# A change to a kernel

A Trainium2 kernel in Tile for eight cores. Each change is traced through the code before it is run; then its result is given, and at the end why.

## The inputs

From the reference program:

~~~python
D_MODEL = 1024
BATCH = 1
SEQ = 2048
DEPTH = 1
HEAD_DIM = 64
CONV_WIDTH = D_MODEL // 2
CONV_GROUPS = CONV_WIDTH // HEAD_DIM
CONV_K = 3
LRU_WIDTH = D_MODEL
LRU_HEADS = LRU_WIDTH // HEAD_DIM
LRU_CONV_K = 4
LRU_C = 8.0
MIX_WIDTH = CONV_WIDTH + LRU_WIDTH
IN_COLS = 3 * CONV_WIDTH + 2 * LRU_WIDTH
D_FF = 4 * D_MODEL
EPS = 1e-6
kernel_name = "hymba_style_shortconv_rglru_block"
_drawn_inputs = setup_float32
def setup_float32(seed: int = 0) -> dict:
    key = jax.random.key(0)
    ks = jax.random.split(key, 20)
    L = DEPTH
    nrm = jax.random.normal
    x = nrm(ks[0], (BATCH, SEQ, D_MODEL), jnp.float32)
    norm_mix_g = 1.0 + 0.02 * nrm(ks[1], (L, D_MODEL), jnp.float32)
    w_in = nrm(ks[2], (L, D_MODEL, IN_COLS), jnp.float32) * D_MODEL ** -0.5
    conv_w = nrm(ks[3], (L, CONV_K, CONV_WIDTH), jnp.float32) * CONV_K ** -0.5
    rnn_conv_w = nrm(ks[4], (L, LRU_CONV_K, LRU_WIDTH), jnp.float32) * LRU_CONV_K ** -0.5
    rnn_conv_b = 0.01 * nrm(ks[5], (L, LRU_WIDTH), jnp.float32)
    w_a = nrm(ks[6], (L, LRU_HEADS, HEAD_DIM, HEAD_DIM), jnp.float32) * HEAD_DIM ** -0.5
    b_a = 0.01 * nrm(ks[7], (L, LRU_WIDTH), jnp.float32)
    w_x = nrm(ks[8], (L, LRU_HEADS, HEAD_DIM, HEAD_DIM), jnp.float32) * HEAD_DIM ** -0.5
    b_x = 0.01 * nrm(ks[9], (L, LRU_WIDTH), jnp.float32)
    a_c = jax.random.uniform(ks[10], (L, LRU_WIDTH), jnp.float32, 0.9, 0.999)
    s = a_c ** (1.0 / LRU_C)
    lru_lambda = jnp.log(s) - jnp.log1p(-s)
    g_norm_conv = 1.0 + 0.02 * nrm(ks[11], (L, CONV_WIDTH), jnp.float32)
    g_norm_rnn = 1.0 + 0.02 * nrm(ks[12], (L, LRU_WIDTH), jnp.float32)
    w_out = nrm(ks[13], (L, MIX_WIDTH, D_MODEL), jnp.float32) * MIX_WIDTH ** -0.5
    norm_mlp_g = 1.0 + 0.02 * nrm(ks[14], (L, D_MODEL), jnp.float32)
    w_mlp_in = nrm(ks[15], (L, D_MODEL, D_FF), jnp.float32) * D_MODEL ** -0.5
    w_mlp_out = nrm(ks[16], (L, D_FF, D_MODEL), jnp.float32) * D_FF ** -0.5
    final_norm_g = 1.0 + 0.02 * nrm(ks[17], (D_MODEL,), jnp.float32)
    return {"x": x, "norm_mix_g": norm_mix_g, "w_in": w_in, "conv_w": conv_w,
            "rnn_conv_w": rnn_conv_w, "rnn_conv_b": rnn_conv_b,
            "w_a": w_a, "b_a": b_a, "w_x": w_x, "b_x": b_x,
            "lru_lambda": lru_lambda, "g_norm_conv": g_norm_conv,
            "g_norm_rnn": g_norm_rnn, "w_out": w_out, "norm_mlp_g": norm_mlp_g,
            "w_mlp_in": w_mlp_in, "w_mlp_out": w_mlp_out,
            "final_norm_g": final_norm_g}
def setup_float32(seed=0):
    import zlib
    import numpy as np
    out = dict(_drawn_inputs(seed))
    spreads = {}
    factors = {'b_a': 28.086,
     'b_x': 21.869,
     'g_norm_conv': 82.129,
     'g_norm_rnn': 62.939,
     'norm_mlp_g': 13.776,
     'final_norm_g': 23.358}
    for name, (base, spread) in spreads.items():
        noise = np.random.default_rng([zlib.crc32(name.encode()), seed]).standard_normal(out[name].shape)
        drawn = base * np.exp(spread * noise) if base else spread * noise
        out[name] = __import__('jax').numpy.asarray(drawn.astype(out[name].dtype))
    for name, factor in factors.items():
        out[name] = (out[name] * factor).astype(out[name].dtype)
    return out
def setup_inputs():
    return {k: jnp.asarray(v).astype(jnp.bfloat16) for k, v in setup_float32(0).items()}
~~~

## The kernel

This version passes the check below.

~~~python
import numpy as np
from concourse import bass, mybir
from concourse.libnrt import (
    PhysicalAddress,
    get_dma_mask_from_physical,
    logical_to_physical_core_id,
)
from concourse.masks import make_identity
F32 = mybir.dt.float32
BF16 = mybir.dt.bfloat16
ACT = mybir.ActivationFunctionType
ALU = mybir.AluOpType
AX = mybir.AxisListType
ENG = mybir.EngineType
D = 1024
T = 256
H = 4
EPS = 1e-6
ALL = [list(range(8))]
NC_A = 6
LNEXP = "natural_log_exp_and_others"
def input_shard_spec():
    return {}
def _core_table():
    t = np.zeros((8, 17, 129), np.float32)
    for core in range(8):
        t[core, :, 128] = float(core > 0)
        for c in range(8):
            blk = t[core, :, c * 16:(c + 1) * 16]
            for k in range(8):
                blk[k, k] = float(0 < c < core)
                blk[8 + k, 8 + k] = float(c < core)
                blk[16, k] = float(c > 0 and c >= core)
    return t
def _send_plan(arm):
    rank = arm.logical % 8
    first = arm.logical - rank
    phys = [logical_to_physical_core_id(first + r, arm.node_id_4 & 1, trn_type="TRN2") for r in range(8)]
    assert phys[rank] % 128 == arm.pa.phys % 128
    masks = [get_dma_mask_from_physical(p, phys[0]) for p in phys]
    return rank, phys[0], [[e for e in range(16) if m >> e & 1] for m in masks]
def kernel(tc, ins, outs):
    nc = tc.nc
    x = ins["x"][0]
    out = outs[0][0]
    w_in = ins["w_in"][0].rearrange("(k p) c -> p k c", p=128)
    w_out = ins["w_out"][0].rearrange("(k p) c -> p k c", p=128)
    w_m1 = ins["w_mlp_in"][0].rearrange("(k p) c -> p k c", p=128)
    w_m2 = ins["w_mlp_out"][0].rearrange("(k p) c -> p k c", p=128)
    table = nc.inline_tensor(_core_table(), name="core_table")
    with (
        tc.sbuf_pool(name="wts", bufs=20) as wpool,
        tc.sbuf_pool(name="const", bufs=1) as cpool,
        tc.sbuf_pool(name="work", bufs=2) as pool,
        tc.psum_pool(name="ps", bufs=8) as pp,
        tc.manual_schedule(engines={ENG.PE, ENG.Activation, ENG.DVE}),
    ):
        def bank(name):
            return pp.tile([128, 512], F32, tag="ps", name=name)
        nc.scalar.preload_act_table_set(LNEXP)
        pid = nc.sync.partition_id()
        xh = cpool.tile([H, D], BF16, name="xh")
        xt = cpool.tile([128, 2, D], BF16, name="xt")
        nc.sync.dma_start(out=xt[:, 0, :], in_=x[bass.ds(pid * T, 128), :])
        nc.sync.dma_start(out=xh[:, :], in_=x[bass.ds((pid * T + 2048 - H) % 2048, H), :])
        nc.sync.dma_start(out=xt[:, 1, :], in_=x[bass.ds(pid * T + 128, 128), :])
        prms = [cpool.tile([128, 128], BF16, name=f"prm{i}") for i in range(2)]
        for t in prms:
            nc.vector.memset(t[:], 0.0)
        bd = {}
        for key in ("w_a", "w_x"):
            bd[key] = cpool.tile([128, 8, 128], BF16, name="bd_" + key)
            nc.vector.memset(bd[key][:], 0.0)
        identf = cpool.tile([128, 128], F32, name="identf")
        make_identity(nc, identf[:])
        row = {}
        def load_prm(eng, key, ap, g, r):
            n = ap.shape[0] * ap.shape[1] // 128
            eng.dma_start(out=prms[g][r:r + n, :], in_=ap.rearrange("a (k p) -> (a k) p", p=128))
            row[key] = g * 8 + r
            return r + n
        load_prm(nc.sync, "g_mix", ins["norm_mix_g"], 0, 0)
        r = 0
        for key, ap in (("rw", ins["rnn_conv_w"][0]), ("rb", ins["rnn_conv_b"]), ("b_a", ins["b_a"]),
                        ("b_x", ins["b_x"]), ("lam", ins["lru_lambda"]), ("cw", ins["conv_w"][0]),
                        ("g_nc", ins["g_norm_conv"]), ("g_nr", ins["g_norm_rnn"]), ("g_mlp", ins["norm_mlp_g"])):
            r = load_prm(nc.gpsimd, key, ap, 1, r)
        def load_in(c, hh):
            w = wpool.tile([128, 8, 256], BF16, tag="w", name=f"wi{c}{hh}")
            nc.sync.dma_start(out=w[:], in_=w_in[:, :, c * 512 + hh * 256:c * 512 + (hh + 1) * 256])
            return w
        wi = {(3, 0): load_in(3, 0)}
        ctab = cpool.tile([17, 129], F32, name="ctab")
        nc.sync.dma_start(out=ctab[:, :], in_=table[bass.ds(pid, 1), :, :].rearrange("o p c -> (o p) c"))
        for key in ("w_a", "w_x"):
            src = ins[key][0].rearrange("(j two) i o -> two i j o", two=2)
            nc.sync.dma_start(out=bd[key][0:64, :, 0:64], in_=src[0])
            nc.sync.dma_start(out=bd[key][64:128, :, 64:128], in_=src[1])
        for c, hh in ((3, 1), (1, 0), (4, 0), (2, 0), (0, 0), (4, 1), (1, 1), (2, 1), (0, 1),
                      (5, 0), (5, 1), (6, 0), (6, 1)):
            wi[c, hh] = load_in(c, hh)
        def load_rows(src, i, name):
            w = wpool.tile([128, 2, 1024], BF16, tag="w", name=name)
            nc.sync.dma_start(out=w[:], in_=src[:, 2 * i:2 * i + 2, :])
            return w
        wo = [load_rows(w_out, i, f"wo{i}") for i in range(6)]
        gfin = {}
        for parts, n in ((1, D), (2, 512), (4, 256)):
            gfin[parts] = cpool.tile([128, n], BF16, name=f"gfin{parts}")
            src = ins["final_norm_g"].rearrange("(h d) -> h d", h=parts)
            m = 128 // parts
            for h in range(parts):
                nc.sync.dma_start(out=gfin[parts][h * m:(h + 1) * m, :], in_=src[h:h + 1, :].broadcast_to([m, n]))
        w1 = []
        for i in range(16):
            w = wpool.tile([128, 8, 256], BF16, tag="w", name=f"w1_{i}")
            nc.sync.dma_start(out=w[:], in_=w_m1[:, :, i * 256:(i + 1) * 256])
            w1.append(w)
        w2 = [load_rows(w_m2, i, f"w2_{i}") for i in range(16)]
        xr = cpool.tile([128, 8, T], BF16, tag="d4", name="xr")
        nc.vector.memset(xr[:, 0:2, :], 0.0)
        wps = bank("warm")
        for i in range(14):
            nc.tensor.matmul(wps[:], lhsT=xr[:, 0, 0:128], rhs=xr[:, 0:2, :], start=True, stop=True)
        ones = cpool.tile([128, 128], BF16, name="ones")
        nc.vector.memset(ones[:], 1.0)
        epsc = cpool.tile([128, 1], F32, name="epsc")
        nc.vector.memset(epsc[:], EPS)
        every = cpool.tile([17, 8, 128], F32, name="every")
        nc.vector.memset(every[:], 1.0)
        junk = pool.tile([128, D], BF16, name="junk", bufs=1)
        junkv = pool.tile([128, D], BF16, tag="ob1", name="junkv", bufs=1)
        ss = cpool.tile([128, 5], F32, name="ss")
        nc.vector.memset(ss[:], 0.0)
        ident = cpool.tile([128, 128], BF16, name="ident")
        nc.vector.tensor_copy(ident[:], identf[:])
        nc.scalar.activation(junk[:, 0:512], xt[:, 0, 0:512], ACT.Square, accum_out=ss[:, 0:1])
        nc.vector.scalar_tensor_tensor(junkv[:, 512:D], xt[:, 0, 512:D], 1.0, xt[:, 0, 512:D], ALU.mult, ALU.mult, accum_out=ss[:, 3:4])
        nc.vector.scalar_tensor_tensor(junkv[0:H, :], xh[:], 1.0, xh[:], ALU.mult, ALU.mult, accum_out=ss[0:H, 2:3])
        nc.vector.tensor_add(ss[:, 0:1], ss[:, 0:1], ss[:, 3:4])
        nc.scalar.activation(junk[:], xt[:, 1, :], ACT.Square, accum_out=ss[:, 1:2])
        rs = cpool.tile([128, 3], F32, name="rs")
        nc.scalar.activation(rs[:], ss[:, 0:3], ACT.Ln, scale=1.0 / D, bias=epsc[:])
        nc.scalar.activation(rs[:], rs[:], ACT.Exp, scale=-0.5)
        diag = cpool.tile([128, 3, 128], BF16, name="diag")
        for b in range(2):
            nc.vector.tensor_scalar_mul(diag[:, b, :], identf[:], rs[:, b:b + 1])
        nc.vector.tensor_scalar(diag[0:H, 2, 0:H], identf[0:H, 0:H], rs[0:H, 2:3], ctab[0:H, 128:129], ALU.mult, ALU.mult)
        pps = pp.tile([128, 2, 128], BF16, tag="ps", name="pps")
        par = cpool.tile([128, 128], F32, name="par")
        def to_cols(g):
            nc.tensor.transpose(pps[:, g, :], prms[g][:], ident[:])
            nc.vector.tensor_copy(par[:, g * 8:8 + g * 112], pps[:, g, 0:8 + g * 104])
        def col(key, j):
            return par[:, row[key] + j:row[key] + j + 1]
        hT = cpool.tile([128, 8, H + T], BF16, tag="e4", name="hT")
        to_cols(0)
        for k in range(8):
            ps = bank("hps")
            ks = slice(k * 128, (k + 1) * 128)
            for b in range(2):
                nc.tensor.matmul(ps[:, H + b * 128:H + (b + 1) * 128], lhsT=xt[:, b, ks], rhs=diag[:, b, :], start=True, stop=True)
            nc.tensor.matmul(ps[:, 0:H], lhsT=xh[:, ks], rhs=diag[0:H, 2, 0:H], start=True, stop=True)
            if k % 2:
                nc.scalar.activation(hT[:, k, :], ps[:, 0:H + T], ACT.Copy, scale=col("g_mix", k))
            else:
                nc.vector.tensor_scalar_mul(hT[:, k, :], ps[:, 0:H + T], col("g_mix", k))
        def gemm_in(dst, colstart, lo):
            c, o = divmod(colstart, 512)
            hh, o = divmod(o, 256)
            for k in range(8):
                nc.tensor.matmul(dst, lhsT=wi[c, hh][:, k, o:o + 128], rhs=hT[:, k, lo:H + T],
                                 start=(k == 0), stop=(k == 7))
        tg = cpool.tile([128, 8, 2, T], BF16, tag="b8", name="tg")
        av = cpool.tile([128, 8, T], F32, tag="a8", name="av")
        m2 = cpool.tile([128, 8, T], BF16, tag="c4", name="m2")
        bxgg = cpool.tile([128, 16, T], BF16, tag="f8", name="bxgg")
        bx, gg = bxgg[:, 0:8, :], bxgg[:, 8:16, :]
        yg = cpool.tile([128, 8, T], BF16, tag="g8a", name="yg")
        ycc = cpool.tile([128, 8, T], BF16, tag="g8b", name="ycc")
        ycn, yc = ycc[:, 0:4, :], ycc[:, 4:8, :]
        sta = cpool.tile([128, 8], F32, name="sta")
        pay = cpool.tile([128, 16], F32, name="pay")
        y2 = cpool.tile([128, 4, T], BF16, name="y2")
        held = {}
        def taps(dst, raw, lo, cols, bias=None):
            n = len(cols)
            ts = []
            for k in range(n):
                t = pool.tile([128, T], BF16, tag=f"tap{k}", name=f"tap{k}")
                ts.append(t)
                if k == n - 1 and bias is not None:
                    nc.vector.tensor_scalar(t[:], raw[:, lo + k:lo + k + T], cols[k], bias, ALU.mult, ALU.add)
                else:
                    nc.vector.tensor_scalar_mul(t[:], raw[:, lo + k:lo + k + T], cols[k])
            if n == 4:
                nc.vector.tensor_add(ts[1][:], ts[0][:], ts[1][:])
                nc.vector.tensor_add(ts[3][:], ts[2][:], ts[3][:])
                nc.vector.tensor_add(dst, ts[1][:], ts[3][:])
            else:
                nc.vector.tensor_add(ts[1][:], ts[0][:], ts[1][:])
                nc.vector.tensor_add(dst, ts[1][:], ts[2][:])
        def tile_r(j):
            ps = bank("xrps")
            gemm_in(ps[:, 0:H + T], 1536 + j * 128, 0)
            if j == 0:
                to_cols(1)
            raw = pool.tile([128, H + T], BF16, bufs=3, name="raw")
            nc.scalar.copy(raw[:], ps[:, 0:H + T])
            taps(xr[:, j, :], raw, 1, [col("rw", 8 * k + j) for k in range(4)], col("rb", j))
        def gates(j):
            pg = bank("gps")
            nc.tensor.matmul(pg[:, 0:T], lhsT=bd["w_a"][:, j, :], rhs=xr[:, j, :], start=True, stop=True)
            nc.tensor.matmul(pg[:, T:2 * T], lhsT=bd["w_x"][:, j, :], rhs=xr[:, j, :], start=True, stop=True)
            nc.scalar.activation(tg[:, j, 0, :], pg[:, 0:T], ACT.Tanh, scale=0.5, bias=hba[:, j:j + 1], accum_out=sta[:, j:j + 1])
            nc.scalar.activation(tg[:, j, 1, :], pg[:, T:2 * T], ACT.Tanh, scale=0.5, bias=hba[:, 8 + j:9 + j])
            nc.scalar.activation(av[:, j, :], tg[:, j, 0, :], ACT.Exp, scale=nsp4[:, j:j + 1], bias=nsp4[:, j:j + 1])
            if j % 2 == 0:
                held["e2"] = pool.tile([128, 2, T], BF16, name="e2")
                held["tv"] = pool.tile([128, 2, T], BF16, name="tv")
            e2, tv = held["e2"], held["tv"]
            nc.scalar.activation(tv[:, j % 2, :], tg[:, j, 0, :], ACT.Tanh, scale=sp4[:, j:j + 1], bias=sp4[:, j:j + 1])
            nc.gpsimd.tensor_mul(e2[:, j % 2, :], av[:, j, :], av[:, j, :])
            nc.gpsimd.tensor_mul(bx[:, j, :], tg[:, j, 1, :], xr[:, j, :])
            nc.gpsimd.tensor_add(bx[:, j, :], bx[:, j, :], xr[:, j, :])
        def post2(j):
            if j % 2:
                nc.vector.scalar_tensor_tensor(m2[:, j - 1:j + 1, :], held["e2"][:], 1.0, held["tv"][:], ALU.add, ALU.mult)
        def tile_c(j):
            pc = bank("pgc")
            gemm_in(pc[:, 0:H + T], 512 + j * 128, 0)
            held["gc", j] = pool.tile([128, H + T], BF16, name="gc")
            nc.scalar.copy(held["gc", j][:], pc[:, 0:H + T])
        def tile_v(j):
            pv = bank("pv")
            gemm_in(pv[:, 0:H + T], 1024 + j * 128, 0)
            cv = pool.tile([128, H + T], BF16, name="cv")
            nc.vector.tensor_mul(cv[:], held["gc", j][:], pv[:, 0:H + T])
            held["ca", j] = pool.tile([128, T], BF16, name="ca")
            taps(held["ca", j][:], cv, 2, [col("cw", 4 * k + j) for k in range(3)])
        def tile_b(j):
            pb = bank("pgb")
            gemm_in(pb[:, 0:T], j * 128, H)
            nc.vector.tensor_mul(yc[:, j, :], held["ca", j][:], pb[:, 0:T])
        def square_c(j):
            nc.scalar.activation(y2[:, j, :], yc[:, j, :], ACT.Square)
        def tile_g(j):
            if j % 2 == 0:
                held["pg"] = bank("pgg")
            gemm_in(held["pg"][:, (j % 2) * T:(j % 2 + 1) * T], 2560 + j * 128, H)
        def gelu(j, ps):
            nc.scalar.activation(gg[:, j:j + 2, :], ps[:].rearrange("p (a t) -> p a t", a=2), ACT.Gelu_apprx_tanh)
        def scaled_gelu(j):
            nc.gpsimd.tensor_scalar_mul(ggr[:, j, :], gg[:, j, :], col("g_nr", j))
        def rstd_bcast(ps, n, name):
            rb = cpool.tile([128, T], F32, name=name)
            nc.scalar.activation(rb[:], ps, ACT.Ln, scale=1.0 / n, bias=epsc[:])
            nc.scalar.activation(rb[:], rb[:], ACT.Exp, scale=-0.5)
            return rb
        seq = "r0 r1 c0 r2 c1 r3 v0 r4 v1 r5 b0 r6 b1 r7 c2 c3 v2 v3 b2 b3".split()
        fn = {"r": tile_r, "c": tile_c, "v": tile_v, "b": tile_b}
        before, after = {}, {}
        for i, s in enumerate(seq):
            n = int(s[1])
            if s[0] == "r":
                after.setdefault(i + 3, []).append((gates, n))
                before.setdefault(i + 5, []).insert(0, (post2, n))
            if s[0] == "b":
                after.setdefault(i + 1, []).append((square_c, n))
        for i, s in enumerate(seq):
            for f, n in before.get(i, []):
                f(n)
            fn[s[0]](int(s[1]))
            if i == 0:
                sp4 = cpool.tile([128, 8], F32, name="sp4")
                nsp4 = cpool.tile([128, 8], F32, name="nsp4")
                lam = par[:, row["lam"]:row["lam"] + 8]
                sab = cpool.tile([128, 8], F32, name="sab")
                w1p = cpool.tile([128, 8], F32, name="w1p")
                wm1 = cpool.tile([128, 8], F32, name="wm1")
                lnw = cpool.tile([128, 8], F32, name="lnw")
                nc.scalar.activation(sab[:], lam, ACT.Abs)
                nc.scalar.activation(sab[:], sab[:], ACT.Exp, scale=-1.0)
                nc.vector.tensor_scalar_add(w1p[:], sab[:], 1.0)
                nc.scalar.activation(lnw[:], w1p[:], ACT.Ln)
                nc.scalar.preload_act_table(ACT.Tanh)
                small = cpool.tile([128, 8], F32, name="small")
                neg = cpool.tile([128, 8], F32, name="neg")
                hba = cpool.tile([128, 16], F32, name="hba")
                nc.vector.tensor_scalar(wm1[:], w1p[:], -1.0, 1e-30, ALU.add, ALU.max)
                nc.vector.tensor_scalar(small[:], w1p[:], 1.0, None, ALU.is_equal)
                nc.vector.tensor_scalar(neg[:], lam, -1.0, 0.0, ALU.mult, ALU.max)
                nc.vector.reciprocal(wm1[:], wm1[:])
                nc.vector.tensor_mul(small[:], small[:], sab[:])
                nc.vector.tensor_scalar_mul(hba[:], par[:, row["b_a"]:row["b_a"] + 16], 0.5)
                nc.vector.tensor_mul(lnw[:], lnw[:], wm1[:])
                nc.vector.tensor_add(neg[:], neg[:], small[:])
                nc.vector.tensor_mul(lnw[:], lnw[:], sab[:])
                nc.vector.tensor_add(sp4[:], lnw[:], neg[:])
                nc.vector.tensor_scalar_mul(sp4[:], sp4[:], 4.0)
                nc.vector.tensor_scalar_mul(nsp4[:], sp4[:], -1.0)
            for f, n in after.get(i, []):
                f(n)
            if i == 18:
                asum = cpool.tile([128, 8], F32, name="asum")
                nc.vector.scalar_tensor_tensor(asum[:], sta[:], float(T), sp4[:], ALU.add, ALU.mult)
                nc.scalar.activation(pay[:, 0:8], asum[:], ACT.Exp, scale=-1.0)
                for q in range(2):
                    nc.scalar.activation(m2[:, 4 * q:4 * q + 4, :], m2[:, 4 * q:4 * q + 4, :], ACT.Sqrt, scale=0.25)
        def bx_mul(j):
            nc.gpsimd.tensor_mul(bx[:, j, :], bx[:, j, :], m2[:, j, :])
        def local_scan(j):
            hl = pool.tile([128, T], F32, name="hl")
            nc.vector.tensor_tensor_scan(hl[:], av[:, j, :], bx[:, j, :], 0.0, ALU.mult, ALU.add)
            if j < 6:
                bx_mul(j + 2)
            nc.gpsimd.tensor_copy(pay[:, 8 + j:9 + j], hl[:, T - 1:T])
        pgg = {}
        for j in range(4):
            tile_g(j)
            pgg[j // 2] = held["pg"]
            if j == 0:
                square_c(3)
        rcps = bank("rcps")
        for j in range(4):
            nc.tensor.matmul(rcps[:, 0:T], lhsT=ones[:], rhs=y2[:, j, :], start=(j == 0), stop=(j == 3))
        rc = rstd_bcast(rcps[:, 0:T], 512, "rc")
        gelu(0, pgg[0])
        gelu(2, pgg[1])
        bx_mul(0)
        bx_mul(1)
        for j in range(8):
            local_scan(j)
        ggr = cpool.tile([128, 8, T], BF16, tag="d4", name="ggr")
        for j in range(4, 8):
            tile_g(j)
            if j == 6:
                cps = bank("cps")
                nc.tensor.transpose(cps[0:16, 0:128], pay[:], identf[:])
                mine = cpool.tile([16, 128], F32, name="mine")
                nc.vector.tensor_copy(mine[:], cps[0:16, 0:128])
            if j % 2:
                gelu(j - 1, held["pg"])
        for j in range(4):
            nc.vector.scalar_tensor_tensor(ycn[:, j, :], yc[:, j, :], col("g_nc", j), rc[:], ALU.mult, ALU.mult)
        nc.scalar.preload_act_table_set(LNEXP)
        with tc.collective(replica_groups=ALL, shared_outs=[every[0:16, :, :]], sems=1) as cc:
            (recv,) = cc.sems
            inc = cc.remote_dma_broadcast_einops(every[0:16, :, :], mine[:], remote_sem=recv, repeat="R p f -> S p R f")
            cc.wait_inc(recv, inc, acquire=[every[:]])
        for j in range(8):
            scaled_gelu(j)
        xc = cpool.tile([128, NC_A, T], BF16, name="xc")
        def conv_half(ps, d, first):
            ds_ = slice(d * 128, (d + 1) * 128)
            for b in range(2):
                nc.tensor.matmul(ps[:, b * 128:(b + 1) * 128], lhsT=xt[:, b, ds_], rhs=ident[:], start=(b == 0 and first), stop=False,
                                 skip_group_check=True)
            for k in range(4):
                nc.tensor.matmul(ps[:, 0:T], lhsT=wo[k // 2][:, k % 2, ds_], rhs=ycn[:, k, :], start=False, stop=(k == 3),
                                 skip_group_check=True)
        for d in range(NC_A):
            ps = bank("wops")
            conv_half(ps, d, True)
            nc.scalar.copy(xc[:, d, :], ps[:, 0:T])
        hin_ps = bank("hinps")
        for c in range(8):
            nc.tensor.matmul(hin_ps[:, c:128:8], lhsT=every[:, c, :], rhs=ctab[:, c * 16:(c + 1) * 16], start=True, stop=True)
        ch_ = cpool.tile([128, 64], F32, name="carH")
        nc.vector.tensor_copy(ch_[:], hin_ps[:, 64:128])
        cH = cpool.tile([128, 64], F32, name="carS")
        nc.vector.tensor_tensor_scan(cH[:], hin_ps[:, 0:64], ch_[:], 0.0, ALU.mult, ALU.add)
        accs = [bank(f"acc{i}") for i in range(4)]
        rrps = bank("rrps")
        for j in range(8):
            hs = pool.tile([128, T], BF16, bufs=3, name="hs")
            nc.vector.tensor_tensor_scan(hs[:], av[:, j, :], bx[:, j, :], cH[:, 8 * j + 7:8 * j + 8], ALU.mult, ALU.add)
            nc.vector.tensor_mul(yg[:, j, :], hs[:], ggr[:, j, :])
            yy = pool.tile([128, T], BF16, name="yy")
            (nc.vector if j >= 6 else nc.gpsimd).tensor_mul(yy[:], hs[:], gg[:, j, :])
            yq = pool.tile([128, T], BF16, name="yq")
            nc.scalar.activation(yq[:], yy[:], ACT.Square)
            def sums():
                nc.tensor.matmul(rrps[:, 0:T], lhsT=ones[:], rhs=yq[:], start=(j == 0), stop=(j == 7))
            for d in range(8):
                nc.tensor.matmul(accs[d // 2][:, (d % 2) * T:(d % 2 + 1) * T],
                                 lhsT=wo[2 + j // 2][:, j % 2, d * 128:(d + 1) * 128], rhs=yg[:, j, :],
                                 start=(j == 0 and d % 2 == 0), stop=(j == 7), skip_group_check=True)
                if j == 7 and d == 4:
                    sums()
            if j < 7:
                sums()
        rr = rstd_bcast(rrps[:, 0:T], 1024, "rr")
        x2g = cpool.tile([128, 8, T], BF16, tag="d4", name="x2g")
        x2b = cpool.tile([128, 8, T], BF16, tag="e4", name="x2b")
        late = {}
        for d in range(NC_A, 8):
            i = d - NC_A
            if i % 2 == 0:
                cb_ = bank("wops2")
            late[d] = cb_[:, (i % 2) * T:(i % 2 + 1) * T]
            conv_half(late[d], d, i % 2 == 0)
        tmps = {}
        def gated(d):
            tmps[d] = pool.tile([128, T], BF16, tag="tmp", name="tmp")
            nc.vector.tensor_mul(tmps[d][:], rr[:], accs[d // 2][:, (d % 2) * T:(d % 2 + 1) * T])
        gated(0)
        for d in range(8):
            if d < 7:
                gated(d + 1)
            nc.vector.tensor_add(x2b[:, d, :], tmps[d][:], late[d] if d in late else xc[:, d, :])
            if d == 0:
                nc.vector.tensor_scalar_mul(x2g[:, d, :], x2b[:, d, :], col("g_mlp", d))
            else:
                nc.scalar.activation(x2g[:, d, :], x2b[:, d, :], ACT.Copy, scale=col("g_mlp", d))
        zs = [cpool.tile([128, 16, T], BF16, tag=t, name="z" + t) for t in ("a8", "b8")]
        def z(f):
            return zs[f // 16][:, f % 16, :]
        def m1(ps, f, k, **kw):
            i = f % 2
            nc.tensor.matmul(ps[:, i * T:(i + 1) * T], lhsT=w1[f // 2][:, k, i * 128:(i + 1) * 128], rhs=x2g[:, k, :], **kw)
        def relu2(ps, f):
            rl = pool.tile([128, 2, T], BF16, tag="e2", name="rl")
            nc.scalar.activation(rl[:], ps[:].rearrange("p (a t) -> p a t", a=2), ACT.Relu)
            nc.vector.tensor_mul(zs[f // 16][:, f % 16:f % 16 + 2, :], rl[:], rl[:])
        NF = 6
        pss = [bank(f"m1a{i}") for i in range(NF // 2)]
        for k in range(8):
            for f in range(NF):
                m1(pss[f // 2], f, k, start=(k == 0 and f % 2 == 0), stop=(k == 7), skip_group_check=True)
        for f in range(0, NF, 2):
            relu2(pss[f // 2], f)
        blocks = [(0, 128, 1), (128, 64, 2), (192, 32, 4), (224, 32, 4)]
        x2t = [cpool.tile([128, D], BF16, tag="c4", name="x2t0")]
        x2t += [cpool.tile([128, D // p], BF16, name=f"x2t{i}") for i, (_, _, p) in enumerate(blocks) if i]
        s2 = cpool.tile([128, 4], F32, name="s2")
        r2 = cpool.tile([128, 4], F32, name="r2")
        comb = {}
        def tokens(i):
            t0, m, p = blocks[i]
            n = D // p
            if p == 1:
                ps = pp.tile([128, D], BF16, tag="ps", name="x2ps")
                for d in range(8):
                    nc.tensor.transpose(ps[:, d * 128:(d + 1) * 128], x2b[:, d, t0:t0 + m], ident[:])
            else:
                ps = bank("x2q")
                for d in range(n // 128):
                    for h in range(p):
                        nc.tensor.matmul(ps[h * m:(h + 1) * m, d * 128:(d + 1) * 128],
                                         lhsT=x2b[:, h * n // 128 + d, t0:t0 + m], rhs=ident[:], start=True, stop=True)
                if p not in comb:
                    comb[p] = cpool.tile([128, p, m], F32, name=f"comb{p}")
                    nc.vector.tensor_reduce(comb[p][:, 0, :], identf[:].rearrange("a (h t) -> a t h", h=p), axis=AX.X, op=ALU.add)
                    for h in range(1, p):
                        nc.vector.tensor_copy(comb[p][:, h, :], comb[p][:, 0, :])
            nc.vector.tensor_copy(x2t[i][:], ps[:, 0:n])
            nc.scalar.activation(junk[:, 0:n], x2t[i][:], ACT.Square, accum_out=s2[:, i:i + 1])
        def over_pieces(ps, p, v):
            nc.tensor.matmul(ps, lhsT=comb[p][:].rearrange("a h t -> a (h t)"), rhs=v, start=True, stop=True)
        for f in range(NF, 32, 2):
            ps = bank("m1ps")
            for i in range(2):
                for k in range(8):
                    m1(ps, f + i, k, start=(k == 0), stop=(k == 7))
            relu2(ps, f)
            if f in (10, 12, 14, 16):
                tokens((f - 10) // 2)
            if f == 20:
                ps = bank("s2ps")
                over_pieces(ps[:, 0:1], 2, s2[:, 1:2])
                over_pieces(ps[:, 1:3], 4, s2[:, 2:4])
                nc.vector.tensor_copy(s2[:, 1:4], ps[:, 0:3])
                nc.vector.tensor_scalar(r2[:], s2[:], 1.0 / D, EPS, ALU.mult, ALU.add)
                nc.vector.reciprocal(r2[:], r2[:])
        gat = [wpool.tile([128, 8, D], BF16, tag="gat0", bufs=1, name="gat0"),
               cpool.tile([128, 8, 512], BF16, tag="f8", name="gat1"),
               cpool.tile([128, 2, D], BF16, tag="g8a", name="gat2"),
               cpool.tile([128, 2, D], BF16, tag="g8b", name="gat3")]
        with tc.collective(replica_groups=ALL, shared_outs=[g[:] for g in gat], sems=4) as cc:
            def ship(i, ob):
                t0, m, p = blocks[i]
                rows = out.rearrange("(r t) d -> r t d", r=8)[:, t0:t0 + m]
                for arm in tc.SwitchCoreId([ENG.Pool], n=512):
                    rank, dst, masks = _send_plan(arm)
                    pa = PhysicalAddress.from_phys(dst)
                    if rank == 0:
                        cc.wait_entry_barrier(synchronizes=[gat[i][:]])
                        cc.wait_inc(cc.sems[i], sum(len(e) for e in masks[1:]), acquire=[gat[i][:]])
                    elif p < 4:
                        cc.remote_dma(gat[i][:, rank, :], ob[:], remote_sem=cc.sems[i], pid=pa.pnc, routing_id=pa.rid,
                                      dma_engine_mask=sum(1 << e for e in masks[rank]))
                    else:
                        n = len(masks[rank]) // p
                        cc.remote_dma_fused([
                            bass.RemoteDMATransfer(
                                dma_engine_mask=sum(1 << e for e in masks[rank][h * n:(h + 1) * n]),
                                srcs=[ob[h * m:(h + 1) * m, :]],
                                dsts=[bass.Dst(gat[i][rank % 4 * m:(rank % 4 + 1) * m, rank // 4, h * D // p:(h + 1) * D // p],
                                               rid=pa.rid, pnc=pa.pnc, write_sem=cc.sems[i].sem)],
                                alu_op=bass.HOSTGEN_ALU_COPY)
                            for h in range(p)])
                with tc.If(pid == 0):
                    nc.sync.dma_start(out=rows[0].rearrange("t (h d) -> h t d", h=p), in_=ob[:])
                    if p < 4:
                        for h in range(p):
                            n = D // p
                            nc.sync.dma_start(out=rows[1:8, :, h * n:(h + 1) * n].rearrange("r t d -> t r d"),
                                              in_=gat[i][h * m:(h + 1) * m, 1:8, :])
                    else:
                        for g in range(2):
                            lo = 0 if g else 1
                            nc.sync.dma_start(out=rows[4 * g + lo:4 * g + 4],
                                              in_=gat[i][lo * m:128, g, :])
            def finish(i, o, so):
                p = blocks[i][2]
                rf = pool.tile([128, 1], F32, name="rf")
                if p > 1:
                    pq = bank("pq")
                    over_pieces(pq[:, 0:1], p, so[:])
                    so = pq
                nc.scalar.activation(rf[:], so[:, 0:1], ACT.Ln, scale=1.0 / D, bias=epsc[:])
                nc.scalar.activation(rf[:], rf[:], ACT.Exp, scale=-0.5)
                ob = pool.tile([128, D // p], BF16, tag=f"ob{p}", bufs=1 if p == 1 else 2, name="ob")
                nc.vector.scalar_tensor_tensor(ob[:], o[:], rf[:], gfin[p][:], ALU.mult, ALU.mult)
                ship(i, ob)
            pending = None
            for bi, (t0, m, p) in enumerate(blocks):
                n = min(D // p, 512)
                groups = D // p // n
                o = pool.tile([128, D // p], F32, tag={1: "o1", 2: "yv", 4: "hl"}[p], bufs=1 if p == 1 else 2, name="o")
                so = pool.tile([128, 2], F32, name="so")
                for g in range(groups):
                    ps = bank("m2ps")
                    gs = slice(g * n, (g + 1) * n)
                    for f in range(32):
                        for h in range(p):
                            nc.tensor.matmul(ps[h * m:(h + 1) * m, 0:n], lhsT=z(f)[:, t0:t0 + m],
                                             rhs=w2[f // 2][:, f % 2, h * n + g * n:h * n + (g + 1) * n],
                                             start=(f == 0), stop=(f == 31))
                        if f == 16 and pending is not None:
                            finish(*pending)
                            pending = None
                    nc.vector.scalar_tensor_tensor(o[:, gs], ps[:, 0:n], r2[:, bi:bi + 1], x2t[bi][:, gs], ALU.mult, ALU.add)
                    nc.scalar.activation(junk[:, gs], o[:, gs], ACT.Square, accum_out=so[:, g:g + 1])
                if groups > 1:
                    nc.vector.tensor_add(so[:, 0:1], so[:, 0:1], so[:, 1:2])
                pending = (bi, o, so[:, 0:1])
            finish(*pending)
~~~

## The check

Each version is built for the chip and then run in the instruction-level simulator with its race detector on. The run must end, and the outputs must be finite and agree with the reference within bounds. A version can fail by a data race, a semaphore race, a deadlock, NaN or inf, wrong values, a read of memory that it has not written, or a refusal by the build. The simulator fills memory that was never written with NaN and refuses most reads of bytes that still belong to an earlier tile. Tile gives a tile its slot at its first write; tiles of one tag take their slots in the order in which the code first writes them, while other ready work may be reordered; a deadlock over slots is found when the kernel is built. The race detector takes semaphore waits and drains, with what follows from them, as order. Queue order serves between TensorE's matmuls and transposes, except in the row-tile case below; on another engine it does not order a compute instruction's write after an earlier compute instruction's read, whatever the distance. It also counts as data races, when nothing orders them, two engines on one PSUM bank and 32-partition quadrant, reads included; two matmuls from different row tiles of one tiling mode into one bank and quadrant; and two Pool instructions in which different Q7 cores both read or both write the same 16 partitions, the cores being counted from each operand's start partition. A wait on an engine's compute instruction covers its earlier compute instructions. Most reads of SBUF or PSUM bytes last written under another tensor's name are refused, padding included.

## Change 1, to the kernel above

~~~diff
--- before.py
+++ after.py
@@ -59,12 +59,13 @@
             return pp.tile([128, 512], F32, tag="ps", name=name)
         nc.scalar.preload_act_table_set(LNEXP)
         pid = nc.sync.partition_id()
-        xh = cpool.tile([H, D], BF16, name="xh")
+        xh = cpool.tile([128, D], BF16, name="xh")
+        nc.vector.memset(xh[:], 0.0)
         xt = cpool.tile([128, 2, D], BF16, name="xt")
         nc.sync.dma_start(out=xt[:, 0, :], in_=x[bass.ds(pid * T, 128), :])
-        nc.sync.dma_start(out=xh[:, :], in_=x[bass.ds((pid * T + 2048 - H) % 2048, H), :])
+        nc.sync.dma_start(out=xh[0:H, :], in_=x[bass.ds((pid * T + 2048 - H) % 2048, H), :])
         nc.sync.dma_start(out=xt[:, 1, :], in_=x[bass.ds(pid * T + 128, 128), :])
-        prms = [cpool.tile([128, 128], BF16, name=f"prm{i}") for i in range(2)]
+        prms = [cpool.tile([128, 128], BF16, name=f"prm{i}") for i in range(3)]
         for t in prms:
             nc.vector.memset(t[:], 0.0)
         bd = {}
@@ -77,14 +78,9 @@
         def load_prm(eng, key, ap, g, r):
             n = ap.shape[0] * ap.shape[1] // 128
             eng.dma_start(out=prms[g][r:r + n, :], in_=ap.rearrange("a (k p) -> (a k) p", p=128))
-            row[key] = g * 8 + r
+            row[key] = g * 64 + r
             return r + n
         load_prm(nc.sync, "g_mix", ins["norm_mix_g"], 0, 0)
-        r = 0
-        for key, ap in (("rw", ins["rnn_conv_w"][0]), ("rb", ins["rnn_conv_b"]), ("b_a", ins["b_a"]),
-                        ("b_x", ins["b_x"]), ("lam", ins["lru_lambda"]), ("cw", ins["conv_w"][0]),
-                        ("g_nc", ins["g_norm_conv"]), ("g_nr", ins["g_norm_rnn"]), ("g_mlp", ins["norm_mlp_g"])):
-            r = load_prm(nc.gpsimd, key, ap, 1, r)
         def load_in(c, hh):
             w = wpool.tile([128, 8, 256], BF16, tag="w", name=f"wi{c}{hh}")
             nc.sync.dma_start(out=w[:], in_=w_in[:, :, c * 512 + hh * 256:c * 512 + (hh + 1) * 256])
@@ -92,12 +88,20 @@
         wi = {(3, 0): load_in(3, 0)}
         ctab = cpool.tile([17, 129], F32, name="ctab")
         nc.sync.dma_start(out=ctab[:, :], in_=table[bass.ds(pid, 1), :, :].rearrange("o p c -> (o p) c"))
+        r = 0
+        for key, ap in (("rw", ins["rnn_conv_w"][0]), ("rb", ins["rnn_conv_b"]), ("lam", ins["lru_lambda"]),
+                        ("b_a", ins["b_a"]), ("b_x", ins["b_x"])):
+            r = load_prm(nc.sync, key, ap, 1, r)
         for key in ("w_a", "w_x"):
             src = ins[key][0].rearrange("(j two) i o -> two i j o", two=2)
-            nc.sync.dma_start(out=bd[key][0:64, :, 0:64], in_=src[0])
-            nc.sync.dma_start(out=bd[key][64:128, :, 64:128], in_=src[1])
-        for c, hh in ((3, 1), (1, 0), (4, 0), (2, 0), (0, 0), (4, 1), (1, 1), (2, 1), (0, 1),
-                      (5, 0), (5, 1), (6, 0), (6, 1)):
+            nc.gpsimd.dma_start(out=bd[key][0:64, :, 0:64], in_=src[0])
+            nc.gpsimd.dma_start(out=bd[key][64:128, :, 64:128], in_=src[1])
+        r = 0
+        for key, ap in (("cw", ins["conv_w"][0]), ("g_nc", ins["g_norm_conv"]), ("g_nr", ins["g_norm_rnn"]),
+                        ("g_mlp", ins["norm_mlp_g"])):
+            r = load_prm(nc.gpsimd, key, ap, 2, r)
+        for c, hh in ((5, 0), (3, 1), (5, 1), (4, 0), (6, 0), (4, 1), (1, 0), (2, 0),
+                      (0, 0), (1, 1), (2, 1), (0, 1), (6, 1)):
             wi[c, hh] = load_in(c, hh)
         def load_rows(src, i, name):
             w = wpool.tile([128, 2, 1024], BF16, tag="w", name=name)
@@ -127,7 +131,8 @@
         epsc = cpool.tile([128, 1], F32, name="epsc")
         nc.vector.memset(epsc[:], EPS)
         every = cpool.tile([17, 8, 128], F32, name="every")
-        nc.vector.memset(every[:], 1.0)
+        pay = cpool.tile([128, 17], F32, name="pay")
+        nc.vector.memset(pay[:, 16:17], 1.0)
         junk = pool.tile([128, D], BF16, name="junk", bufs=1)
         junkv = pool.tile([128, D], BF16, tag="ob1", name="junkv", bufs=1)
         ss = cpool.tile([128, 5], F32, name="ss")
@@ -136,7 +141,7 @@
         nc.vector.tensor_copy(ident[:], identf[:])
         nc.scalar.activation(junk[:, 0:512], xt[:, 0, 0:512], ACT.Square, accum_out=ss[:, 0:1])
         nc.vector.scalar_tensor_tensor(junkv[:, 512:D], xt[:, 0, 512:D], 1.0, xt[:, 0, 512:D], ALU.mult, ALU.mult, accum_out=ss[:, 3:4])
-        nc.vector.scalar_tensor_tensor(junkv[0:H, :], xh[:], 1.0, xh[:], ALU.mult, ALU.mult, accum_out=ss[0:H, 2:3])
+        nc.vector.scalar_tensor_tensor(junkv[0:H, :], xh[0:H, :], 1.0, xh[0:H, :], ALU.mult, ALU.mult, accum_out=ss[0:H, 2:3])
         nc.vector.tensor_add(ss[:, 0:1], ss[:, 0:1], ss[:, 3:4])
         nc.scalar.activation(junk[:], xt[:, 1, :], ACT.Square, accum_out=ss[:, 1:2])
         rs = cpool.tile([128, 3], F32, name="rs")
@@ -145,12 +150,13 @@
         diag = cpool.tile([128, 3, 128], BF16, name="diag")
         for b in range(2):
             nc.vector.tensor_scalar_mul(diag[:, b, :], identf[:], rs[:, b:b + 1])
-        nc.vector.tensor_scalar(diag[0:H, 2, 0:H], identf[0:H, 0:H], rs[0:H, 2:3], ctab[0:H, 128:129], ALU.mult, ALU.mult)
-        pps = pp.tile([128, 2, 128], BF16, tag="ps", name="pps")
-        par = cpool.tile([128, 128], F32, name="par")
+        nc.vector.tensor_scalar_mul(diag[:, 2, 0:H], identf[:, 0:H], rs[:, 2:3])
+        nc.vector.tensor_scalar_mul(diag[0:H, 2, 0:H], diag[0:H, 2, 0:H], ctab[0:H, 128:129])
+        pps = pp.tile([128, 3, 128], BF16, tag="ps", name="pps")
+        par = cpool.tile([128, 192], F32, name="par")
         def to_cols(g):
             nc.tensor.transpose(pps[:, g, :], prms[g][:], ident[:])
-            nc.vector.tensor_copy(par[:, g * 8:8 + g * 112], pps[:, g, 0:8 + g * 104])
+            nc.vector.tensor_copy(par[:, g * 64:(g + 1) * 64], pps[:, g, 0:64])
         def col(key, j):
             return par[:, row[key] + j:row[key] + j + 1]
         hT = cpool.tile([128, 8, H + T], BF16, tag="e4", name="hT")
@@ -160,7 +166,7 @@
             ks = slice(k * 128, (k + 1) * 128)
             for b in range(2):
                 nc.tensor.matmul(ps[:, H + b * 128:H + (b + 1) * 128], lhsT=xt[:, b, ks], rhs=diag[:, b, :], start=True, stop=True)
-            nc.tensor.matmul(ps[:, 0:H], lhsT=xh[:, ks], rhs=diag[0:H, 2, 0:H], start=True, stop=True)
+            nc.tensor.matmul(ps[:, 0:H], lhsT=xh[:, ks], rhs=diag[:, 2, 0:H], start=True, stop=True)
             if k % 2:
                 nc.scalar.activation(hT[:, k, :], ps[:, 0:H + T], ACT.Copy, scale=col("g_mix", k))
             else:
@@ -180,7 +186,6 @@
         ycc = cpool.tile([128, 8, T], BF16, tag="g8b", name="ycc")
         ycn, yc = ycc[:, 0:4, :], ycc[:, 4:8, :]
         sta = cpool.tile([128, 8], F32, name="sta")
-        pay = cpool.tile([128, 16], F32, name="pay")
         y2 = cpool.tile([128, 4, T], BF16, name="y2")
         held = {}
         def taps(dst, raw, lo, cols, bias=None):
@@ -230,7 +235,10 @@
             pc = bank("pgc")
             gemm_in(pc[:, 0:H + T], 512 + j * 128, 0)
             held["gc", j] = pool.tile([128, H + T], BF16, name="gc")
-            nc.scalar.copy(held["gc", j][:], pc[:, 0:H + T])
+            if j < 2:
+                nc.scalar.copy(held["gc", j][:], pc[:, 0:H + T])
+            else:
+                nc.vector.tensor_copy(held["gc", j][:], pc[:, 0:H + T])
         def tile_v(j):
             pv = bank("pv")
             gemm_in(pv[:, 0:H + T], 1024 + j * 128, 0)
@@ -243,22 +251,50 @@
             gemm_in(pb[:, 0:T], j * 128, H)
             nc.vector.tensor_mul(yc[:, j, :], held["ca", j][:], pb[:, 0:T])
         def square_c(j):
-            nc.scalar.activation(y2[:, j, :], yc[:, j, :], ACT.Square)
+            nc.gpsimd.tensor_mul(y2[:, j, :], yc[:, j, :], yc[:, j, :])
         def tile_g(j):
-            if j % 2 == 0:
+            if j in (0, 2, 4, 5, 6):
                 held["pg"] = bank("pgg")
-            gemm_in(held["pg"][:, (j % 2) * T:(j % 2 + 1) * T], 2560 + j * 128, H)
-        def gelu(j, ps):
-            nc.scalar.activation(gg[:, j:j + 2, :], ps[:].rearrange("p (a t) -> p a t", a=2), ACT.Gelu_apprx_tanh)
-        def scaled_gelu(j):
-            nc.gpsimd.tensor_scalar_mul(ggr[:, j, :], gg[:, j, :], col("g_nr", j))
+            o = (j % 2) * T
+            gemm_in(held["pg"][:, o:o + T], 2560 + j * 128, H)
+            if j < 4 and j % 2:
+                nc.vector.tensor_copy(gg[:, j - 1:j + 1, :], held["pg"][:].rearrange("p (a t) -> p a t", a=2))
+            elif j == 4:
+                nc.vector.tensor_copy(gg[:, j, :], held["pg"][:, o:o + T])
+            elif j > 4:
+                held["pg", j] = held["pg"]
+        def gelu_late():
+            nc.scalar.activation(gg[:, 5, :], held["pg", 5][:, T:2 * T], ACT.Gelu_apprx_tanh)
+            nc.scalar.activation(gg[:, 6:8, :], held["pg", 7][:].rearrange("p (a t) -> p a t", a=2), ACT.Gelu_apprx_tanh)
+        def gelu_early():
+            nc.scalar.activation(gg[:, 0:5, :], gg[:, 0:5, :], ACT.Gelu_apprx_tanh)
+            nc.scalar.preload_act_table_set(LNEXP)
+        def roots():
+            asum = cpool.tile([128, 8], F32, name="asum")
+            nc.vector.scalar_tensor_tensor(asum[:], sta[:], float(T), sp4[:], ALU.add, ALU.mult)
+            nc.scalar.activation(pay[:, 0:8], asum[:], ACT.Exp, scale=-1.0)
+            nc.scalar.preload_act_table(ACT.Sqrt)
+            for q in range(2):
+                nc.scalar.activation(m2[:, 4 * q:4 * q + 4, :], m2[:, 4 * q:4 * q + 4, :], ACT.Sqrt, scale=0.25)
+        def scan_two(j0):
+            for j in (j0, j0 + 1):
+                (nc.vector if j < 2 else nc.gpsimd).tensor_mul(bx[:, j, :], bx[:, j, :], m2[:, j, :])
+            for j in (j0, j0 + 1):
+                hl = pool.tile([128, T], F32, bufs=3, name="hl")
+                nc.vector.tensor_tensor_scan(hl[:], av[:, j, :], bx[:, j, :], 0.0, ALU.mult, ALU.add)
+                nc.gpsimd.tensor_copy(pay[:, 8 + j:9 + j], hl[:, T - 1:T])
+        mine = cpool.tile([17, 128], F32, name="mine")
+        def send_carry():
+            cps = bank("cps")
+            nc.tensor.transpose(cps[0:17, 0:128], pay[:], identf[:])
+            nc.vector.tensor_copy(mine[:], cps[0:17, 0:128])
         def rstd_bcast(ps, n, name):
             rb = cpool.tile([128, T], F32, name=name)
             nc.scalar.activation(rb[:], ps, ACT.Ln, scale=1.0 / n, bias=epsc[:])
             nc.scalar.activation(rb[:], rb[:], ACT.Exp, scale=-0.5)
             return rb
-        seq = "r0 r1 c0 r2 c1 r3 v0 r4 v1 r5 b0 r6 b1 r7 c2 c3 v2 v3 b2 b3".split()
-        fn = {"r": tile_r, "c": tile_c, "v": tile_v, "b": tile_b}
+        seq = "r0 r1 g0 r2 g1 r3 g2 r4 g3 r5 g4 r6 c0 r7 c1 v0 v1 b0 b1 c2 c3 v2 v3 b2 g5 b3 g6 g7".split()
+        fn = {"r": tile_r, "c": tile_c, "v": tile_v, "b": tile_b, "g": tile_g}
         before, after = {}, {}
         for i, s in enumerate(seq):
             n = int(s[1])
@@ -266,10 +302,16 @@
                 after.setdefault(i + 3, []).append((gates, n))
                 before.setdefault(i + 5, []).insert(0, (post2, n))
             if s[0] == "b":
-                after.setdefault(i + 1, []).append((square_c, n))
+                after.setdefault(i, []).append((square_c, n))
+        after.setdefault(5, []).append((to_cols, 2))
+        before.setdefault(18, []).append((roots,))
+        before.setdefault(19, []).append((gelu_early,))
+        for q in range(4):
+            before.setdefault(21 + q, []).append((scan_two, 2 * q))
+        after.setdefault(26, []).append((send_carry,))
         for i, s in enumerate(seq):
-            for f, n in before.get(i, []):
-                f(n)
+            for f, *n in before.get(i, []):
+                f(*n)
             fn[s[0]](int(s[1]))
             if i == 0:
                 sp4 = cpool.tile([128, 8], F32, name="sp4")
@@ -299,57 +341,20 @@
                 nc.vector.tensor_add(sp4[:], lnw[:], neg[:])
                 nc.vector.tensor_scalar_mul(sp4[:], sp4[:], 4.0)
                 nc.vector.tensor_scalar_mul(nsp4[:], sp4[:], -1.0)
-            for f, n in after.get(i, []):
-                f(n)
-            if i == 18:
-                asum = cpool.tile([128, 8], F32, name="asum")
-                nc.vector.scalar_tensor_tensor(asum[:], sta[:], float(T), sp4[:], ALU.add, ALU.mult)
-                nc.scalar.activation(pay[:, 0:8], asum[:], ACT.Exp, scale=-1.0)
-                for q in range(2):
-                    nc.scalar.activation(m2[:, 4 * q:4 * q + 4, :], m2[:, 4 * q:4 * q + 4, :], ACT.Sqrt, scale=0.25)
-        def bx_mul(j):
-            nc.gpsimd.tensor_mul(bx[:, j, :], bx[:, j, :], m2[:, j, :])
-        def local_scan(j):
-            hl = pool.tile([128, T], F32, name="hl")
-            nc.vector.tensor_tensor_scan(hl[:], av[:, j, :], bx[:, j, :], 0.0, ALU.mult, ALU.add)
-            if j < 6:
-                bx_mul(j + 2)
-            nc.gpsimd.tensor_copy(pay[:, 8 + j:9 + j], hl[:, T - 1:T])
-        pgg = {}
-        for j in range(4):
-            tile_g(j)
-            pgg[j // 2] = held["pg"]
-            if j == 0:
-                square_c(3)
+            for f, *n in after.get(i, []):
+                f(*n)
         rcps = bank("rcps")
         for j in range(4):
             nc.tensor.matmul(rcps[:, 0:T], lhsT=ones[:], rhs=y2[:, j, :], start=(j == 0), stop=(j == 3))
         rc = rstd_bcast(rcps[:, 0:T], 512, "rc")
-        gelu(0, pgg[0])
-        gelu(2, pgg[1])
-        bx_mul(0)
-        bx_mul(1)
-        for j in range(8):
-            local_scan(j)
-        ggr = cpool.tile([128, 8, T], BF16, tag="d4", name="ggr")
-        for j in range(4, 8):
-            tile_g(j)
-            if j == 6:
-                cps = bank("cps")
-                nc.tensor.transpose(cps[0:16, 0:128], pay[:], identf[:])
-                mine = cpool.tile([16, 128], F32, name="mine")
-                nc.vector.tensor_copy(mine[:], cps[0:16, 0:128])
-            if j % 2:
-                gelu(j - 1, held["pg"])
         for j in range(4):
             nc.vector.scalar_tensor_tensor(ycn[:, j, :], yc[:, j, :], col("g_nc", j), rc[:], ALU.mult, ALU.mult)
+        gelu_late()
         nc.scalar.preload_act_table_set(LNEXP)
-        with tc.collective(replica_groups=ALL, shared_outs=[every[0:16, :, :]], sems=1) as cc:
+        with tc.collective(replica_groups=ALL, shared_outs=[every[:]], sems=1) as cc:
             (recv,) = cc.sems
-            inc = cc.remote_dma_broadcast_einops(every[0:16, :, :], mine[:], remote_sem=recv, repeat="R p f -> S p R f")
+            inc = cc.remote_dma_broadcast_einops(every[:], mine[:], remote_sem=recv, repeat="R p f -> S p R f")
             cc.wait_inc(recv, inc, acquire=[every[:]])
-        for j in range(8):
-            scaled_gelu(j)
         xc = cpool.tile([128, NC_A, T], BF16, name="xc")
         def conv_half(ps, d, first):
             ds_ = slice(d * 128, (d + 1) * 128)
@@ -375,7 +380,7 @@
         for j in range(8):
             hs = pool.tile([128, T], BF16, bufs=3, name="hs")
             nc.vector.tensor_tensor_scan(hs[:], av[:, j, :], bx[:, j, :], cH[:, 8 * j + 7:8 * j + 8], ALU.mult, ALU.add)
-            nc.vector.tensor_mul(yg[:, j, :], hs[:], ggr[:, j, :])
+            nc.vector.scalar_tensor_tensor(yg[:, j, :], hs[:], col("g_nr", j), gg[:, j, :], ALU.mult, ALU.mult)
             yy = pool.tile([128, T], BF16, name="yy")
             (nc.vector if j >= 6 else nc.gpsimd).tensor_mul(yy[:], hs[:], gg[:, j, :])
             yq = pool.tile([128, T], BF16, name="yq")
@@ -528,7 +533,7 @@
             for bi, (t0, m, p) in enumerate(blocks):
                 n = min(D // p, 512)
                 groups = D // p // n
-                o = pool.tile([128, D // p], F32, tag={1: "o1", 2: "yv", 4: "hl"}[p], bufs=1 if p == 1 else 2, name="o")
+                o = pool.tile([128, D // p], F32, tag={1: "o1", 2: "yv", 4: "hl"}[p], bufs={1: 1, 2: 2, 4: 3}[p], name="o")
                 so = pool.tile([128, 2], F32, name="so")
                 for g in range(groups):
                     ps = bank("m2ps")
~~~

### Trace

1. The diff in order.
 - `xh` grows from H to 128 partitions with a memset; its DMA fills `xh[0:H, :]`.
 - A third `prm` tile; rows regrouped with `g * 64 + r`; `bd` loads move to the Pool queue, some parameters to SP; the `wi` order changes (tag `w`).
 - `every` loses its memset; `pay` becomes [128, 17] with a column of ones.
 - The halo matmul gets K=128; `pps` is [128, 3, 128], `par` [128, 192].
 - `gc` copies are split between ScalarE and VectorE; `square_c` moves to Pool.
 - `tile_g` enters `seq`; new `gelu_early`, `gelu_late`, `roots`, `scan_two`, `send_carry`; `hl` gets 3 slots.
 - The broadcast carries 17 partitions; `ggr` goes; `yg` uses one `scalar_tensor_tensor`; the `o` of tag `hl` gets 3 buffers.

2. Halo: does K=128 pull in unwritten bytes? `nc.vector.memset(xh[:], 0.0)` writes all rows before the DMA. `ss` is zeroed, so rows 4..127 of `rs[:, 2:3]` are exp(-0.5 ln 1e-6) = 1000, finite. `identf[:, 0:H]` is 0 there, so `diag[:, 2, 0:H]` is 0 on those rows. Rows 0..3 are then multiplied by `ctab[0:H, 128:129]`. The product equals the old one.

3. Parameter rows. Group 1: rw 0..31, rb 32..39, lam 40..47, b_a 48..55, b_x 56..63, hence columns 64..127 of `par`. `hba` reads 16 from `row["b_a"]` = 112, which is b_a then b_x. Group 2: cw 12, g_nc 4, g_nr 8, g_mlp 8, rows 0..31, columns 128..159. The copy takes 64 columns for each g, within the 192. `pps` uses 768 bytes, one bank. `to_cols(2)` runs after index 5; the first `col("cw", ...)` is at v0, index 15.

4. Weight order: all 14 (c, hh) pairs appear once. With 6 `wo` tiles they fill the 20 slots, and `w1_0` waits for a release by r or g matmuls, which wait on no later load. No cycle.

5. Schedule by index: 0 r0, 1 r1, 2 g0, 3 r2, 4 g1, 5 r3, 6 g2, 7 r4, 8 g3, 9 r5, 10 g4, 11 r6, 12 c0, 13 r7, 14 c1, 15 v0, 16 v1, 17 b0, 18 b1, 19 c2, 20 c3, 21 v2, 22 v3, 23 b2, 24 g5, 25 b3, 26 g6, 27 g7. `gates(0)` follows 3; `gates(1)` follows 4; `post2(1)` precedes 6 and `gates(2)` follows 6, so `held["e2"]` is not replaced early. Last: `gates(7)` follows 16; `before[18]` is post2(7), then roots. `roots` therefore has all of `sta` and `m2`. `scan_two` at 21..24 follows it, and `send_carry` after 26 follows all scans.

6. PSUM: does anything stay held too long? `pps` lives through eight `hps` tiles, leaving seven banks that rotate. g0/g1 share a bank, read at 4; g4 is copied at 10. g5 has its own bank, its upper half read by `held["pg", 5][:, T:2 * T]`; g6/g7 share one. Both are freed by `gelu_late`, whose predecessors on ScalarE wait for `rcps`, itself issued after g7. PE needs no more than the other six banks up to there. A later `start` in a shared bank clears bits of a finished half, and the Trainium skill's PSUM page says it clears bits, not data. No cycle.

7. Engines and races. `square_c` on Pool reads `yc` and writes `y2`, both SBUF. `pay` columns 0..7 are written by ScalarE, 8..15 by Pool, 16 by VectorE: disjoint bytes, all before the transpose. All added Pool compute operands start at partition 0, so each Q7 core keeps its own partitions. `hl` scan j=3 reuses the slot of j=0 after its Pool copy, under a wait that Tile makes. `gc` with two slots: c2 at 19 comes after v0 at 15.

8. Values. `gg` holds pre-activations rounded to bf16, then takes Gelu in place over 0..4, all written by index 10. The `yg` product is the same with one rounding fewer. Nothing exceeds bf16 noise.

9. Exchange: `mine` is [17, 128], wholly written by the copy of `cps[0:17, 0:128]`. "R p f -> S p R f" names all S and all R, so the own slot is included on its face. Whether the helper takes 17 partitions is not printed; no fault is shown.

10. Space. `hl` grows by 1024 bytes, prm and par by 256 each, `pay` by 4. Is there room? In bytes per partition:
 - `wpool`: 20×4096 + 16384 = 98304.
 - `cpool`, inputs and constants: xh 2048, xt 4096, prm 768, bd 4096, identf 512, ctab 516, gfin 3584, d4 4096, ones 256, epsc 4, every 4096, ss 20, ident 256, rs 12, diag 768, par 768; subtotal 25896.
 - `cpool`, rest: e4 4160, b8 8192, a8 8192, c4 4096, f8 8192, g8a 4096, g8b 4096, sta 32, pay 68, y2 2048, eight small 256, hba 64, asum 32, rc and rr 2048, mine 512, xc 3072, carries 512, x2t1..3 2048, s2 and r2 32, combs 1024; subtotal 52772. Together 78668.
 - `pool`: junk 2048, ob1 2048, taps 4096, raw 1560, e2 2048, tv 2048, gc 1040, cv 1040, ca 1024, hl 3072, hs 1536, yy, yq and tmp 3072, rf 8, o1 4096, yv 4096, so 16, ob2 2048, ob4 1024; total 35920.
 Sum: 212892. The Trainium skill's SBUF page gives 224 − 16 ≈ 208 KiB, 212992 bytes. Bare contents leave 100 bytes.

11. Is the bare sum what is reserved? SBUF tiles are padded, read here as 32 bytes per partition. Padding adds: ctab 28, epsc 28, ss 12, rs 20, pay 28, s2 and r2 32, raw 72, gc 48, cv 48, rf 56, so 48; in all 420. The sum becomes 213312, over 212992 by 320. The version before has 1024 less in hl, 512 less in prm and par, and a 64-byte `pay` instead of 96: 211744, which fits with 1248 to spare. So the growth of 1568 crosses the limit under this reading, while the passing code stays below it.

12. Weighing. Steps 2 to 8 close on order, values and banks. Step 9 leaves a helper unseen. Step 11 gives the one counted fault: the third `hl` slot with the wider `prm` and `par` overruns SBUF by a few hundred bytes, met at the build before anything runs. It depends on the padding reading and on a limit stated as approximate, so the margin is thin either way. The forecast is a refusal for lack of space, with a pass the main alternative.

Verdict before the run: the build refuses it (chance of passing: 45 in 100).

### Result

The version was refused by the build.

~~~text
ValueError: Not enough space for pool "work" with 35.34375 kb per partition, max_allocated=0 in MemoryType.SB. There was 34.875 kb per partition left
Pool allocated at kernel.py:67
~~~

## Trying a fix

Step 11 found it. The message's 35.34375 kb for pool "work" are 36192 bytes, the padded count; its 34.875 kb left are 35712. So 480 bytes are missing. `rc` and `rr` never overlap in use: one shared slot frees 1024 and keeps the third `hl` slot.

~~~diff
--- before.py
+++ after.py
@@ -290,5 +290,5 @@
             nc.vector.tensor_copy(mine[:], cps[0:17, 0:128])
         def rstd_bcast(ps, n, name):
-            rb = cpool.tile([128, T], F32, name=name)
+            rb = cpool.tile([128, T], F32, tag="rstd", name=name)
             nc.scalar.activation(rb[:], ps, ACT.Ln, scale=1.0 / n, bias=epsc[:])
             nc.scalar.activation(rb[:], rb[:], ACT.Exp, scale=-0.5)
~~~

The space left for "work" becomes 36736 bytes against 36192, a margin of 544. `rr` takes the slot after the four `ycn` products, the last readers of `rc`; they precede every product with `rr`, and none waits for `rr`, so no cycle arises. `rr` is wholly written before it is read. The remaining risk is a fault that the build refusal hid, above all the broadcast of 17 partitions, whose helper is unprinted. Chance of passing: 77 in 100.

The patched version passed the check.

The run confirms that sharing one slot between `rc` and `rr` closes the 480-byte gap, and that the 17-partition broadcast passes the check; the patched version was not run on a chip. The patch cures the fault. It gives up no part of the change and no overlap: the scans and products behind `rrps` already follow the `ycn` products on VectorE. The margin of 544 bytes is counted and was not printed by the run.

## Why change 1 failed

The message gives the rule: when a pool is placed, its slots must fit in what the pools before it left. Counted back from the message's figures, before the change "work" needed 35168 bytes and 36256 were left, a spare of 1088; a growth of 1568 used that up. Widening `xh` to 128 partitions costs nothing, since a tile of fewer partitions still reserves its bytes on all of them.

On a chip. The build refuses this version, so no program exists and nothing reaches a chip.

The trace in hindsight. The forecast was right. Step 11 decided it, after the bare sum of step 10; the "work" contents with padding, 35920 + 272 bytes, equal the message's figure.

Step 11 is false in "over 212992 by 320": the message gives 480. It is also false in "1248 to spare": 1088. Both miss the same 160 bytes, which lie outside "work" and in no printed tile sum. Its padding unit was a reading, which the "work" figure bears out.

Step 9 rested on an unseen helper. The patched version keeps the 17-partition broadcast and passes, so that doubt closes in the simulator. Steps 3, 5 and 6, on parameter rows, schedule and banks, hold there too.

To carry over. When a change adds a slot to a tag or widens constants in a kernel whose SBUF is almost full, sum every pool with each slot padded to 32 bytes, and treat a remainder of a few hundred bytes as undecided, since some reserved bytes may not be printed.
